# A change to a kernel

A Trainium2 kernel in Tile. Each change is traced through the code before it is run; then its result is given, and at the end why.

## The inputs

From the reference program:

~~~python
D_MODEL = 1024
BATCH = 1
SEQ = 256
DEPTH = 2
GRID_W = 64
CTX_LEN = 256
EPS = 1e-6
ROPE_BASE = 10000.0
MLA_HEADS = 8
MLA_NOPE = 64
MLA_ROPE = 32
MLA_V = 64
MLA_Q_RANK = 256
MLA_KV_RANK = 128
Q_BLOCK = 128
RET_HEADS = 4
RET_DK = 64
RET_DV = 128
RET_CHUNK = 128
GLA_HEADS = 4
GLA_DK = 64
GLA_DV = 128
GLA_GATE_RANK = 16
GLA_TAU = 16.0
GLA_CHUNK = 64
N_BRANCH = 3
BRANCH_W = 512
D_FF = 2816
N_EXPERTS = 8
TOP_K = 2
N_DENSE = (DEPTH + 1) // 2
N_MOE = DEPTH // 2
IN_SPLITS = (
    MLA_Q_RANK, MLA_KV_RANK, MLA_ROPE,
    RET_HEADS * RET_DK, RET_HEADS * RET_DK, RET_HEADS * RET_DV, RET_HEADS * RET_DV,
    GLA_HEADS * GLA_DK, GLA_HEADS * GLA_DK, GLA_HEADS * GLA_DV, GLA_HEADS * GLA_DV,
    2 * GLA_GATE_RANK,
    N_BRANCH * D_MODEL,
)
IN_TOTAL = sum(IN_SPLITS)
kernel_name = 'hybrid_mla_retnet_gla_moe_prefix_dit'
~~~

The reference program's inputs, by name, type and shape:

~~~text
x: float32 [1, 256, 1024]
c: float32 [1, 1024]
ctx: float32 [1, 256, 1024]
c_ctx: float32 [1024]
mod_w: float32 [2, 1024, 6144]
mod_b: float32 [2, 6144]
norm1_w: float32 [2, 1024]
norm2_w: float32 [2, 1024]
w_in: float32 [2, 1024, 6592]
mla_q_norm: float32 [2, 256]
mla_w_uq: float32 [2, 256, 768]
mla_kv_norm: float32 [2, 128]
mla_w_ukv: float32 [2, 128, 1024]
ret_decay_logit: float32 [2, 2, 4]
ret_norm_w: float32 [2, 512]
gla_w_gate: float32 [2, 2, 16, 256]
gla_b_gate: float32 [2, 2, 256]
gla_norm_w: float32 [2, 512]
w_branch: float32 [2, 3, 512, 1024]
w_out: float32 [2, 1024, 1024]
ffn_w_gate: float32 [1, 1024, 2816]
ffn_w_up: float32 [1, 1024, 2816]
ffn_w_down: float32 [1, 2816, 1024]
moe_router: float32 [1, 1024, 8]
moe_w_gate: float32 [1, 8, 1024, 2816]
moe_w_up: float32 [1, 8, 1024, 2816]
moe_w_down: float32 [1, 8, 2816, 1024]
final_norm_w: float32 [1024]
~~~

## The kernel

This version passes the check below. Parts that the changes do not touch are left out, as marked.

~~~python
from contextlib import ExitStack
import numpy as np
import concourse.bass as bass
import concourse.tile as tile
from concourse import mybir
F32 = mybir.dt.float32
F32R = mybir.dt.float32r
I32 = mybir.dt.int32
AF = mybir.ActivationFunctionType
OP = mybir.AluOpType
AX = mybir.AxisListType.X
D = 1024
KT = D // 128
CTX = 256
NT = 4
EPS = 1e-6
GRID_W = 64
IN_TOTAL = 6592
C_CQ, C_RQ, C_RK, C_RV, C_RG, C_GQ, C_GK, C_GV, C_GR, C_GZ, C_BG = (
    0, 416, 672, 928, 1440, 1952, 2208, 2464, 2976, 3488, 3520)
FF = 2816
NFT = FF // 128
NE = 8
MLA_SCALE = 96.0 ** -0.5
S1 = ((3, 2, 2), 5, 9)
S2 = ((16, 1, 1), 6, 1)
PARTS = {"S": (32,), "L": (64,), "M": (64, 32), "H": (128,), "B": (128, 32)}
KINDS = "LMSBMLMS"
SLOTS = {k: sum(v) for k, v in PARTS.items()}
OVER = "H"
GROUPS = [(0, 8), (8, 8), (16, 6)]
UNITS = [(p, g) for ps in ((0,), (1,), (2, 3), (4,), (5,), (6,), (7,)) for g in range(3) for p in ps]
AHEAD = 2
MODS = 16
GLUE = 100000
PACE = 2.05, 1.7, 1.65
def _constants():
# ... lines 38 to 40 left out
    def put(name, a):
        a = np.asarray(a, f).reshape(128, -1)
        off[name] = (sum(c.shape[1] for c in cols), a.shape[1])
        cols.append(a)
    put("ident", np.eye(128))
    def angles(pos, half):
        inv = (f(10000.0) ** (-np.arange(half, dtype=f) / f(half))).astype(f)
        ang = pos.astype(f)[:, None] * inv[None, :]
        return np.cos(ang).astype(f), np.sin(ang).astype(f)
# ... lines 50 to 53 left out
        cc, sc = angles(pos % GRID_W, 8)
# ... lines 55 to 68 left out
    same = (s_ // 64) == blk
    def rng(lo, hi):
        return ((s_ > lo) & (s_ <= hi)).astype(f)
# ... lines 72 to 74 left out
    def rng2(lo, hi):
        return ((s_ >= lo) & (s_ < hi)).astype(f)
    c = blk * 64 + 32
    bwd = [rng2(i_, 128), rng2(0, i_), rng2(i_, c) - rng2(c, i_),
           np.where(i_ < 64, rng2(i_, 64), rng2(64, i_))]
    put("gm0", np.concatenate(fwd, 1) / 16.0)
    put("gm1", np.concatenate(bwd, 1) / 16.0)
    put("mfb", np.concatenate([np.where(same, (i_ >= s_), 1.0), same & (i_ <= s_)], 1))
    put("upper", s_ < i_)
    put("iota", np.broadcast_to(1 + np.arange(128), (128, 128)))
    put("iota64", np.broadcast_to(65 + np.arange(128) % 32, (128, 128)))
    put("iota128", np.broadcast_to(129 + np.arange(128) % 32, (128, 128)))
    e = np.arange(8)
    put("place", np.broadcast_to(e, (128, 8)))
    put("tie", np.broadcast_to(7 - np.arange(7), (128, 7)))
    rank = np.empty(7)
    rank[sorted(range(7), key=lambda j: -SLOTS[KINDS[j + 1]])] = np.arange(7)
    put("rankat", np.broadcast_to(rank, (128, 7)))
    put("cap", np.broadcast_to([SLOTS[c] for c in KINDS], (128, 8)))
    put("elt", np.broadcast_to((e[None, :] < e[:, None]).reshape(1, 64), (128, 64)))
    return np.ascontiguousarray(np.concatenate(cols, 1)), off
CST, COFF = _constants()
class Cols:
    def __init__(s, t, c0):
        s.t, s.c0 = t, c0
    def __getitem__(s, i):
        p, n, c = i
        return s.t[p, n, c.start - s.c0:(512 if c.stop is None else c.stop) - s.c0]
class Kern:
    def __init__(s, tc, A, out):
        s.tc, s.nc, s.A, s.out = tc, tc.nc, A, out
        s.n = 0
        s.nw, s.every = 0, 0
        s.wq = None
        s.queue, s.last_mm = [], None
    def t(s, pool, shape, dt=F32, tag=None, bufs=None):
        s.n += 1
        kw = {} if bufs is None else {"bufs": bufs}
        return pool.tile(list(shape), dt, name=f"{tag}_{s.n}", tag=tag, **kw)
    def ps(s, tag):
        return s.t(s.pp, [128, 512], F32, tag, s.psb[tag])
    def cst(s, name, shape=None):
        return s.cm[name]
    def consts(s, pool, names):
        o0 = COFF[names[0]][0]
        o1 = sum(COFF[names[-1]])
        c = s.t(pool, [128, o1 - o0], F32, "c_" + names[0], 1)
        s.nc.gpsimd.dma_start(c, s.A["cst"][:, o0:o1])
        for n in names:
            o, w = COFF[n]
            s.cm[n] = c[:, o - o0:o - o0 + w]
    def region(s, name, **kw):
        return s.tc.tile_pool(name=f"{name}{s.n}", bufs=1, reuse_waits="tile", **kw)
    def load(s, out, in_):
        s.last = s.nc.sync.dma_start(out, in_).ins
    def copy(s, eng, out, in_):
        if eng == "a":
            s.nc.scalar.copy(out, in_)
        else:
            s.nc.vector.tensor_copy(out, in_)
    def split(s, hi, lo, src):
        h = s.nc.scalar.copy(hi, src)
        l = s.nc.vector.tensor_tensor(lo, src, hi.bitcast(F32), OP.subtract)
        return h.ins, l.ins
    def weight(s, src, scale=None, more=None):
        a, b0 = src.shape[1], src.shape[2]
        b = b0 + (0 if more is None else more.shape[2])
        hi = s.t(s.ring, [128, a, b], F32R, "wh", s.rb[1])
        lo = s.t(s.ring, [128, a, b], F32R, "wl", s.rb[2])
        st = -(-a // s.rp)
        for k in range(0, a, st):
            n = min(st, a - k)
            raw = s.t(s.ring, [128, n, b], F32, "raw", s.rb[0])
            s.load(raw[:, :, :b0], src[:, k:k + n])
            if more is not None:
                s.load(raw[:, :, b0:], more[:, k:k + n])
            if scale is None:
                s.split(hi[:, k:k + n], lo[:, k:k + n], raw)
            else:
                for j in range(n):
                    f = scale[:, k + j:k + j + 1]
                    s.nc.scalar.mul(hi[:, k + j], raw[:, j], f)
                    s.nc.vector.scalar_tensor_tensor(lo[:, k + j], raw[:, j], f, hi[:, k + j].bitcast(F32),
                                                     OP.mult, OP.subtract)
        return hi, lo
    def mm3(s, ps, l, r, first, last):
        m = s.nc.tensor.matmul
        m(ps, l[0], r[0], start=first, stop=False)
        m(ps, l[0], r[1], start=False, stop=False)
        s.last_mm = m(ps, l[1], r[0], start=False, stop=last).ins
    def mmw(s, ps, items, first, last, wleft):
        m = s.nc.tensor.matmul
        ops = []
        for l, r in items:
            ops.append((l[0], r[0]))
            ops.append((l[0], r[1]) if wleft else (l[1], r[0]))
        for l, r in items:
            ops.append((l[1], r[0]) if wleft else (l[0], r[1]))
        for i, (l, r) in enumerate(ops):
            s.last_mm = m(ps, l, r, start=first and i == 0, stop=last and i == len(ops) - 1).ins
    def later(s, n, f):
        s.queue.append([n, f])
    def step(s):
        for e in s.queue:
            e[0] -= 1
        s.flush(0)
    def flush(s, n=99):
        due = [f for k, f in s.queue if k <= n]
        s.queue = [e for e in s.queue if e[0] > n]
        for f in due:
            with s.tc.issue_after(s.last_mm):
                f()
    def side_by_side(s, ops):
        last = None
        for args, kw in ops:
            with ExitStack() as es:
                if last is not None:
                    es.enter_context(s.tc.issue_after(last))
                    es.enter_context(s.tc.high_priority(offset=GLUE))
                last = s.nc.tensor.matmul(*args, **kw).ins
    def rsqrt(s, out, v, n):
        s.nc.vector.tensor_scalar(v, v, EPS, None, OP.add)
        s.nc.gpsimd.tensor_tensor(out, v, s.mhalf[:, :n], OP.pow)
    def small(s, n, tag="sm"):
        return s.t(s.cp, [128, n], F32, f"{tag}{n}", 6)
    def start(s):
        nc, A = s.nc, s.A
        cp = s.cp
        s.cm = {}
        s.consts(cp, ["ident", "sel2"])
        s.ident = s.cst("ident")
        s.vrow = {}
        s.nrow = 0
        s.vcol = cp.tile([128, 72], F32, name="vcol")
        s.vectors(nc.scalar, ("c", "c_ctx"))
        th = s.t(s.sb, [128, 512], F32, "th", 4)[:, :16]
        nc.scalar.activation(th, s.vcol[:, 0:16], AF.Tanh, scale=0.5)
        nc.vector.scalar_tensor_tensor(th, th, 1.0, s.vcol[:, 0:16], OP.add, OP.mult)
        s.cond = cp.tile([128, KT, 2], F32, name="cond")
# ... lines 214 to 217 left out
        s.mhalf = cp.tile([128, 8], F32, name="mhalf")
        nc.gpsimd.memset(s.mhalf, -0.5)
        s.one = cp.tile([128, 1], F32, name="one")
        nc.gpsimd.memset(s.one, 1.0)
        s.vectors(nc.scalar, ("norm1_w", "norm2_w"))
    def vectors(s, q, names):
        nc = s.nc
        rows = s.t(s.sb, [128, 128], F32, "t2", s.nt2)
        r0 = s.nrow
        for name in names:
# ... lines 228 to 240 left out
    def head_norms(s):
        s.vectors(s.nc.gpsimd, ("mla_q_norm", "mla_kv_norm", "ret_norm_w", "gla_norm_w"))
        s.hn = s.cp.tile([128, 16], F32, name="hn")
        r0 = s.vrow["ret_norm_w"][0]
        s.nc.vector.tensor_scalar(s.hn, s.vcol[:, r0:r0 + 16], 0.5, None, OP.mult)
    def vc(s, name, l, per):
        r = s.vrow[name][0] + l * per
        return s.vcol[:, r:r + per]
    def mod_start(s):
        nc = s.nc
        rows = s.t(s.sb, [96, 128], F32, "t2", s.nt2)
        nc.scalar.dma_start(rows, s.A["mod_b"].rearrange("l (r p) -> (l r) p", p=128))
        ps = s.ps("tr")
        nc.tensor.transpose(ps[:, :96], rows, s.ident[:96, :96])
        s.bcol = s.cp.tile([128, 2, 48], F32, name="bcol")
        nc.vector.tensor_copy(s.bcol, ps[:, :96].rearrange("p (l r) -> p l r", l=2))
        s.modc = [s.cp.tile([128, 48, 2], F32, name=f"modc{l}") for l in range(2)]
        nc.gpsimd.memset(s.modc[1], 0.0)
        s.mdone, s.mchain, s.mrun = (0, 0), s.mod_chain(), True
    def mod_load(s, raw, l, c, n):
        s.load(raw, s.A["mod_w"][l].rearrange("(k p) c -> p k c", p=128)[:, :, c * 128:(c + n) * 128])
        return l, c, n, raw
    def mod_mm(s, l, c, n, raw):
        nc = s.nc
        ps = s.ps("mm")
        w = n * 128
        for k in range(KT):
            j = 32 * (k % 4)
            nc.tensor.matmul(ps[j:j + 32, :w], s.cond32[:, k, :], raw[:, k, :], start=(k < 4), stop=(k >= 4))
        part = s.t(s.sb, [128, 512], F32, "t2", s.nt2)
        nc.scalar.copy(part[:, :w], ps[:, :w])
        return l, c, n, part
    def mod_fin(s, l, c, n, part):
        nc = s.nc
        pt = s.ps("mm")
        for b in range(n):
            nc.tensor.matmul(pt[:, 2 * b:2 * b + 2], part[:, b * 128:(b + 1) * 128], s.cst("sel2"),
                             start=True, stop=True)
        nc.vector.tensor_tensor(s.modc[l][:, c:c + n, :], pt[:, :2 * n].rearrange("p (b s) -> p b s", b=n),
                                s.bcol[:, l, c:c + n].unsqueeze(2).to_broadcast([128, n, 2]), OP.add)
    def mod_chain(s):
        nc = s.nc
        def load(l, c, q):
            raw = s.t(s.sb, [128, 2, 512], F32, "mraw", 1)
            s.load(raw, s.A["mod_w"][l].rearrange("(k p) c -> p k c", p=128)[:, 2 * q:2 * q + 2, c * 128:c * 128 + 512])
            return raw
        def sums(acc, raw, q, m):
            for j in range(2):
                k = 2 * q + j
                for st in range(m):
                    f = s.cond[:, k, st:st + 1]
                    if k == 0:
                        nc.scalar.mul(acc[:, st], raw[:, j], f)
                    else:
                        nc.vector.scalar_tensor_tensor(acc[:, st], raw[:, j], f, acc[:, st], OP.mult, OP.add)
        def rows(acc, m):
            ps = s.ps("mm")
            w = m * 128
            for b in range(4):
                nc.tensor.matmul(ps[32 * b:32 * b + 32, :w], s.one.to_broadcast([128, 32]), acc[:, :, b * 128:(b + 1) * 128],
                                 start=True, stop=True)
            part = s.t(s.sb, [128, 512], F32, "t2", s.nt2)
            nc.scalar.copy(part[:, :w], ps[:, :w])
            return part
        def cols(l, c, part, m):
            pt = s.ps("mm")
            for st in range(m):
                nc.tensor.transpose(pt[:, st * 128:(st + 1) * 128], part[:, st * 128:(st + 1) * 128], s.ident)
            nc.vector.tensor_tensor(s.modc[l][:, c:c + 4, :m],
                                    pt[:, :m * 128].rearrange("p (s b r) -> p b s r", s=m, r=32)[:, :, :, 0],
                                    s.bcol[:, l, c:c + 4].unsqueeze(2).to_broadcast([128, 4, m]), OP.add)
            s.mdone = (l, c + 4)
        todo = [(l, c) for l in range(2) for c in range(0, 48, 4) if (l, c) >= (0, 16)]
        raw = load(*todo[0], 0)
        fin = None
        for i, (l, c) in enumerate(todo):
            m = 1 if (l, c) >= (1, 16) else 2
            yield
# ... lines 319 to 335 left out
    def tick(s):
        s.nw += 1
        if s.every and s.nw // s.every > (s.nw - 1) // s.every:
            s.trickle()
    def trickle(s):
        if s.mrun and next(s.mchain, "end") == "end":
            s.mrun = False
    def mod_until(s, l, c):
        while s.mdone < (l, c):
            next(s.mchain)
    def mod_scale(s, l, part, w, out=None, k0=0, k1=KT):
        out = s.t(s.cp, [128, KT, 2], F32, "cola", 2) if out is None else out
        n = k1 - k0
        s.nc.vector.scalar_tensor_tensor(out[:, k0:k1], s.modc[l][:, part * 8 + k0:part * 8 + k1], 1.0,
                                         w[:, k0:k1].unsqueeze(2).to_broadcast([128, n, 2]), OP.add, OP.mult)
        return out
    def mod_shift(s, l, part):
        return s.modc[l][:, part * 8:part * 8 + 8]
    def mod_rows(s, l, part, k, f=1.0, pool=None):
        nc = s.nc
        g = s.t(pool or s.rg, [128, 1024], F32, f"grow{k}", 1)
        for j in range(2):
            ps = s.ps("sc")
            for b in range(4):
                i = part * 8 + j * 4 + b
                nc.tensor.matmul(ps[:, b * 128:(b + 1) * 128], s.modc[l][:, i, k:k + 1].to_broadcast([128, 128]),
                                 s.ident, start=True, stop=True)
            nc.scalar.mul(g[:, j * 512:(j + 1) * 512], ps, f)
        return g
    def norm_xn(s, x, out):
        nc = s.nc
        v, r = s.small(1), s.small(1)
        nc.scalar.activation(out, x, AF.Square, scale=1.0 / 32.0, accum_out=v)
        s.rsqrt(r, v, 1)
        nc.vector.tensor_scalar(out, x, r, None, OP.mult)
        return r
# ... lines 372 to 376 left out
            def tile(t, x):
                if t % 2 == 0:
                    xt = s.s8(F32, (128, 2, 1024))
                    xn[t], xn[t + 1] = xt[:, 0], xt[:, 1]
                s.norm_xn(x, xn[t])
                if t == 1:
                    N.u = s.u_tiles()
                for j, n in enumerate((n1 if t == 1 else n0) if t % 2 else ()):
                    s.later(n, lambda k=2 * j: s.u_part(N.u, xn, a, b, t < 2, k))
            @staticmethod
            def rest():
                for k in range(0, KT, 2):
                    s.u_part(N.u, xn, a, b, 0, k)
        return N
    def u_tiles(s):
        return s.t(s.sb, [128, KT, 512], F32R, "uh", 1), s.t(s.sb, [128, KT, 512], F32R, "ul", 1)
# ... lines 393 to 423 left out
    def nat(s, chunks, n, act, tiles, evac):
        jobs = []
        for t in tiles:
            a, b = n(t) if callable(n) else (0, n)
            def items(c, t=t, a=a, b=b):
                hi, lo, k0, nk = c
                sl = slice(t * 128, (t + 1) * 128)
                return [((act[0][:, k0 + k, sl], act[1][:, k0 + k, sl]), (hi[:, k, a:b], lo[:, k, a:b]))
                        for k in range(nk)]
            jobs.append((lambda ps, a=a, b=b: ps[:, a:b], items, False, lambda ps, t=t: evac(t, ps)))
        s.pairs(chunks, jobs)
    def cols(s, chunks, act, c0, evac):
        jobs = []
        for m in range(4):
            a = c0(m) if callable(c0) else c0
            def items(c, m=m, a=a):
                hi, lo, k0, nk = c
                sl = slice(m * 128, (m + 1) * 128)
                return [((hi[:, k, sl], lo[:, k, sl]), (act[0][:, k0 + k, a:512], act[1][:, k0 + k, a:512]))
                        for k in range(nk)]
            jobs.append((lambda ps, a=a: ps[:, a:], items, True, lambda ps, m=m: evac(m, ps)))
        s.pairs(chunks, jobs)
    def tra(s, chunks, m0, M, act, c0, c1, ps=None):
        ps = s.ps("mm") if ps is None else ps
        kk = sum(c[3] for c in chunks)
        i = 0
        for hi, lo, k0, nk in chunks:
            s.mmw(ps[:M, c0:c1], [((hi[:, k, m0:m0 + M], lo[:, k, m0:m0 + M]),
                                   (act[0][:, k0 + k, c0:c1], act[1][:, k0 + k, c0:c1])) for k in range(nk)],
                  i == 0, i + nk == kk, True)
            i += nk
        s.tick()
        return ps
    def wcols(s, w, c0, n, scale=None, more=None):
        K = w.shape[0] // 128
        v = w.rearrange("(k p) c -> p k c", p=128)
        step = min(K, max(1, 2048 // n))
        out = []
        for k0 in range(0, K, step):
            nk = min(step, K - k0)
            hi, lo = s.weight(v[:, k0:k0 + nk, c0:c0 + n], None if scale is None else scale[:, k0:k0 + nk],
                              more=more and v[:, k0:k0 + nk, more[0]:sum(more)])
            out.append((hi, lo, k0, nk))
        return out
    def rope(s, x, nh, w, half, cos, sin):
# ... lines 469 to 483 left out
        nc.vector.tensor_tensor(x, a, b, OP.add)
    def s8(s, dt=F32, shape=(128, 4, 512)):
        return s.t(s.sb, shape, dt, "s8", s.ns8)
    def two(s, c0, dt=F32):
        if c0:
            b = s.s8(dt, (128, 2, 4, 512 - c0))
            return [Cols(b[:, i], c0) for i in range(2)]
        return [Cols(s.s8(dt), 0) for i in range(2)]
# ... lines 492 to 497 left out
        def evac(t, ps):
            qq = t in TQ
            v, r = s.small(2), s.small(2)
            j = s.t(s.sb, [128, 512], F32, "t2", s.nt2)
            if qq:
                nc.scalar.activation(j[:, :256], ps[:, 0:256], AF.Square, scale=1.0 / 16.0, accum_out=v[:, 0:1])
            nc.scalar.activation(j[:, 256:384], ps[:, 256:384], AF.Square, scale=128.0 ** -0.5,
                                 accum_out=v[:, 1:2])
            lo = 0 if qq else 1
            s.rsqrt(r[:, lo:2], v[:, lo:2], 2 - lo)
            cn = s.t(s.sb, [128, 512], F32, "t2", s.nt2)
            if qq:
                nc.vector.tensor_scalar(cn[:, 0:256], ps[:, 0:256], r[:, 0:1], None, OP.mult)
            nc.vector.tensor_scalar(cn[:, 256:384], ps[:, 256:384], r[:, 1:2], None, OP.mult)
            both = s.t(s.sb, [128, 2, 32], F32, "kr", NT)
            kr, s.gz[t] = both[:, 0:1], both[:, 1]
            s.kr[t] = kr
            nc.scalar.copy(both.rearrange("p a b -> p (a b)"), ps[:, 384:448])
            if t >= 2:
                s.rope(kr, 1, 32, 8, s.cst("mcos")[:, (t - 2) * 32:(t - 1) * 32],
                       s.cst("msin")[:, (t - 2) * 32:(t - 1) * 32])
            def rest():
                pt = s.ps("tr")
                b0 = 0 if qq else 2
                for b in range(b0, 3):
                    nc.tensor.transpose(pt[:, b * 128:(b + 1) * 128], cn[:, b * 128:(b + 1) * 128], s.ident)
                sl = slice(t * 128, (t + 1) * 128)
                s.split(s.cqh[:, b0:3, sl], s.cql[:, b0:3, sl],
                        pt[:, b0 * 128:384].rearrange("p (b q) -> p b q", q=128))
            s.later(2, rest)
        ch = s.wcols(A["w_in"][l], 0, 416, more=(C_GZ, 32))
        s.nat(ch, 448, u, range(NT), evac)
    def mla_up(s, l, TQ):
# ... lines 531 to 534 left out
        kT = [s.s8(F32, (96, 4, 512)) for _ in range(2)]
        vv = s.s8()
        def turn(n, dst, sl):
            for g in range(2):
                pt = s.ps("tr")
                for h in range(4):
                    nc.tensor.transpose(pt[:96, h * 128:(h + 1) * 128], n[:, g * 4 + h, :], s.ident)
                s.copy("v" if g else "a", dst[g][:, :, sl], pt[:96].rearrange("p (h q) -> p h q", h=4))
        for t in range(NT):
# ... lines 544 to 546 left out
            if t in TQ:
# ... lines 548 to 559 left out
                if t >= 2:
                    s.rope(qn[:, :, 64:96], 8, 32, 8, s.cst("mcos")[:, (t - 2) * 32:(t - 1) * 32],
                           s.cst("msin")[:, (t - 2) * 32:(t - 1) * 32])
                s.later(2, lambda qn=qn, sl=sl: turn(qn, qT, sl))
            kn = s.t(s.rg, [128, 8, 96], F32, "qn", 2)
# ... lines 565 to 580 left out
    def mla_attn(s, qT, kT, vv, need_ctx):
# ... lines 582 to 585 left out
        for hp in range(4):
            po = s.ps("sc")
            for q0, nk in streams:
# ... lines 589 to 596 left out
                        ps = s.ps("sc")
# ... lines 598 to 612 left out
                s.side_by_side([((po[hh * 64:hh * 64 + 64, q0 * 128:q0 * 128 + 256],
                                  vv[:, j, (hp * 2 + hh) * 64:(hp * 2 + hh + 1) * 64], pTs[hh][:, j, :]),
                                 dict(start=(j == 0), stop=(j == nk - 1)))
                                for j in range(nk) for hh in (1, 0)])
            s.split(yh[:, hp, c0:], yl[:, hp, c0:], po[:, c0:])
        return yh, yl
    def silu_gate(s, l, c, o, u, TQ):
        nc = s.nc
        def evac(t, ps):
            th = s.t(s.sb, [128, 512], F32, "th", 4)
            nc.scalar.activation(th, ps, AF.Tanh, scale=0.5)
            nc.vector.scalar_tensor_tensor(th, th, 1.0, ps, OP.add, OP.mult)
            nc.vector.tensor_tensor(o[:, t], o[:, t], th, OP.mult)
        s.nat(s.wcols(s.A["w_in"][l], c, 512), 512, u, TQ, evac)
    def ret_in(s, l, u, TQ):
        nc, A = s.nc, s.A
        qkT = s.s8()
        def evac(t, ps):
            lo = 0 if t in TQ else 256
            x = s.t(s.sb, [128, 512], F32, "t2", s.nt2)
            s.copy("a", x[:, lo:], ps[:, lo:])
            if t >= 2:
                s.rope(x.rearrange("p (h d) -> p h d", d=64), 8, 64, 32,
                       s.cst("rcos")[:, (t - 2) * 32:(t - 1) * 32], s.cst("rsin")[:, (t - 2) * 64:(t - 1) * 64])
            def rest():
                pt = s.ps("tr")
                b0 = lo // 128
                for b in range(b0, 4):
                    nc.tensor.transpose(pt[:, b * 128:(b + 1) * 128], x[:, b * 128:(b + 1) * 128], s.ident)
                s.copy("v", qkT[:, b0:, t * 128:(t + 1) * 128], pt[:, lo:].rearrange("p (b q) -> p b q", q=128))
            s.later(3, rest)
        s.nat(s.wcols(A["w_in"][l], C_RQ, 512), lambda t: (0 if t in TQ else 256, 512), u, range(NT), evac)
        return qkT
    def ret_decay(s):
        nc = s.nc
        x = s.t(s.sb, [128, 512], F32, "t2", s.nt2)[:, :16]
        src = s.A["ret_decay_logit"].rearrange("l d h -> (l d h)").unsqueeze(0).to_broadcast([128, 16])
        nc.gpsimd.dma_start(x, src)
        e = s.t(s.sb, [128, 512], F32, "t2", s.nt2)[:, :16]
        nc.scalar.activation(e, x, AF.Abs)
        nc.scalar.activation(e, e, AF.Exp, scale=-1.0)
        nc.scalar.activation(e, e, AF.Ln, bias=1.0)
        s.lg = s.cp.tile([128, 16], F32, name="rlg")
        nc.vector.scalar_tensor_tensor(s.lg, x, 0.0, e, OP.min, OP.subtract)
        s.lgn = s.cp.tile([128, 16], F32, name="rlgn")
        nc.vector.tensor_scalar(s.lgn, s.lg, -1.0, None, OP.mult)
        s.lg256 = s.cp.tile([128, 16], F32, name="rl256")
        nc.vector.tensor_scalar(s.lg256, s.lg, 256.0, None, OP.mult)
    def ret_D(s, l, h, ctx):
        nc = s.nc
        f, b = l * 8 + h, l * 8 + 4 + h
        d = s.cst("dist")
        D = s.t(s.rg, [128, 512], F32, "D", 3)
        tmp = s.t(s.sb, [128, 512], F32, "t2", s.nt2)
        if ctx:
            nc.scalar.activation(D, d, AF.Exp, bias=s.lg256[:, f:f + 1], scale=s.lg[:, f:f + 1])
# ... lines 669 to 677 left out
    def ret_core(s, l, qkT, rv, out, need_ctx):
# ... lines 679 to 681 left out
        for h in range(4):
            pr, hh = h // 2, h % 2
            if hh == 0:
                Ams = [s.t(s.rg, [128, 6, 256], F32, "retA", 2) for _ in range(2)]
                for kts, q0, ctx, o in blocks:
                    if o != 4 or not need_ctx:
                        Ds = [s.ret_D(l, h + y, ctx) for y in range(2)]
                    pss = [s.ps("sc") for _ in range(2)]
                    s.side_by_side([((pss[y][:, j * 256:(j + 1) * 256],
                                      qkT[64 * y:64 * y + 64, 2 + pr, kt * 128:(kt + 1) * 128],
                                      qkT[64 * y:64 * y + 64, pr, q0:q0 + 256]), dict(start=True, stop=True))
                                    for j, kt in enumerate(kts) for y in (1, 0)])
                    for ps, A_, D in zip(pss, Ams, Ds):
                        nc.vector.scalar_tensor_tensor(A_[:, o:o + 2].rearrange("p a b -> p (a b)"), ps, 0.125, D,
                                                       OP.mult, OP.mult)
            Am = Ams[hh]
            O = s.ps("sc")
            for t in range(T0, NT):
                srcs = [(0, 0), (1, 1)] if t < 2 else [(2, 0), (3, 1), (4, 2), (5, 3)]
                q0 = (t % 2) * 128
                for i, (a, kt) in enumerate(srcs):
                    nc.tensor.matmul(O[:, t * 128:(t + 1) * 128], Am[:, a, q0:q0 + 128],
                                     rv[:, kt, h * 128:(h + 1) * 128], start=(i == 0), stop=(i == len(srcs) - 1))
# ... lines 705 to 716 left out
    def yT(s, y, tiles):
        nc = s.nc
        yh, yl = s.two(tiles[0] * 128, F32R)
        def turn(t):
            pt = s.ps("tr")
            for b in range(4):
                nc.tensor.transpose(pt[:, b * 128:(b + 1) * 128], y[:, t, b * 128:(b + 1) * 128], s.ident)
            sl = slice(t * 128, (t + 1) * 128)
            s.split(yh[:, :, sl], yl[:, :, sl], pt.rearrange("p (b q) -> p b q", q=128))
        for i, t in enumerate(tiles):
            s.later(2 + i, lambda t=t: turn(t))
        return yh, yl
    def gla_gate(s, l):
        nc, A = s.nc, s.A
        gzw = s.s8(F32, (33, 2, 512))
        gz, wg = gzw[:, 0], gzw[:, 1]
        nc.gpsimd.memset(gz[32:33], 1.0)
        nc.gpsimd.memset(wg, 0.0)
        for d in range(2):
            nc.gpsimd.dma_start(wg[16 * d:16 * d + 16, 256 * d:256 * d + 256], A["gla_w_gate"][l, d])
        nc.gpsimd.dma_start(wg[32:33, :], A["gla_b_gate"][l].rearrange("d c -> (d c)").unsqueeze(0))
        pt = s.ps("tr")
        for t in range(NT):
            nc.tensor.transpose(pt[:32, t * 128:(t + 1) * 128], s.gz[t], s.ident)
        s.copy("a", gz[0:32], pt[0:32])
        return gzw
    def gla_in(s, l, u, TQ, gzw):
        nc, A = s.nc, s.A
        gz, wg = gzw[:, 0], gzw[:, 1]
        c0 = TQ[0] * 128
        la, e = s.s8(), s.s8()
        for t in range(NT):
            ps = s.ps("mm")
            nc.tensor.matmul(ps, gz[:, t * 128:(t + 1) * 128], wg, start=True, stop=True)
            nc.scalar.activation(e[:, t], ps, AF.Abs)
            nc.vector.tensor_scalar(la[:, t], ps, 0.0, None, OP.min)
        nc.scalar.activation(e, e, AF.Exp, scale=-1.0)
        nc.scalar.activation(e, e, AF.Ln, bias=1.0)
        nc.vector.tensor_tensor(la, la, e, OP.subtract)
        gqk = s.s8()
        def evac(m, ps):
            if m < 2:
                nc.scalar.mul(gqk[:, m, c0:], ps[:, c0:], 0.125)
            else:
                s.copy("a", gqk[:, m], ps)
        s.cols(s.wcols(A["w_in"][l], C_GQ, 512), u, lambda m: c0 if m < 2 else 0, evac)
        gv = s.s8()
        s.nat(s.wcols(A["w_in"][l], C_GV, 512), 512, u, range(NT), lambda t, ps: s.copy("a", gv[:, t], ps))
        return la, gqk, gv
    def gla_states(s):
        S = []
        for d in range(2):
            S.append([])
            for p in range(2):
                S[d].append([])
                for v in range(2):
                    x = s.t(s.rg, [128, 256], F32, f"S{d}{p}{v}", 1)
                    s.nc.gpsimd.memset(x, 0.0)
                    S[d][p].append(x)
        return S
    def gla_core(s, la, gqk, gv, out, need_ctx):
        nc = s.nc
        S = s.gla_states()
        order = {0: [0, 1, 2, 3], 1: [1, 0, 3, 2]}
        ver = [0, 0]
        seen = [0, 0]
        pre = {}
        def prep(t, d, q_on):
            r = []
            buf = s.s8(F32, (128, 2, 5, 128))
            for p in range(2):
                pa = s.ps("sc")
                w = 512 if q_on else 256
                nc.tensor.matmul(pa[:, :w], la[:, t, d * 256 + p * 128:d * 256 + (p + 1) * 128],
                                 s.cst(f"gm{d}")[:, :w], start=True, stop=True)
                ex = s.t(s.rg, [128, 5, 128], F32, "gex", 2)
                nc.scalar.activation(ex[:, :w // 128].rearrange("p a b -> p (a b)"), pa[:, :w], AF.Exp)
                sl = slice(t * 128, (t + 1) * 128)
                q, k = gqk[:, p, sl], gqk[:, 2 + p, sl]
                dec = s.t(s.sb, [128, 1], F32, "gdec", 8)
                e = 127 if d == 0 else 0
                nc.vector.tensor_copy(dec, ex[:, 0, e:e + 1])
                kk = buf[:, p, 0:2]
                qq = off = None
                if q_on:
                    nc.scalar.activation(ex[:, 4], pa[:, 256:384], AF.Exp, scale=-1.0)
                    qq = buf[:, p, 2:4]
                    nc.vector.tensor_tensor(qq, q.unsqueeze(1).to_broadcast([128, 2, 128]), ex[:, 0:3:2], OP.mult)
                    nc.vector.tensor_tensor(kk, k.unsqueeze(1).to_broadcast([128, 2, 128]), ex[:, 1:5:3], OP.mult)
                    off = buf[:, p, 4]
                    a, b = (slice(64, 128), slice(0, 64)) if d == 0 else (slice(0, 64), slice(64, 128))
                    nc.vector.tensor_tensor(off[:, a], q[:, a], ex[:, 3, a], OP.mult)
                    nc.vector.tensor_tensor(off[:, b], k[:, b], ex[:, 3, b], OP.mult)
                else:
                    nc.vector.tensor_tensor(kk[:, 0], k, ex[:, 1], OP.mult)
                r.append((qq, kk, off, dec))
            pre[t, d] = r
        def update(t, d):
            r = pre[t, d]
            pt = s.ps("tr")
            for p in range(2):
                nc.tensor.transpose(pt[:, p * 128:(p + 1) * 128], r[p][1][:, 0], s.ident)
            kn = s.t(s.rg, [128, 256], F32, "gkn", 2)
            s.copy("a", kn, pt[:, :256])
            pd = s.ps("sc")
            for p in range(2):
                nc.tensor.matmul(pd[:, p * 256:(p + 1) * 256], kn[:, p * 128:(p + 1) * 128],
                                 gv[:, t, p * 256:(p + 1) * 256], start=True, stop=True)
            o, n = S[d], seen[d]
            for p in range(2):
                old, new = o[p][n % 2], o[p][(n + 1) % 2]
# ... lines 828 to 836 left out
        def state(d):
            return None if seen[d] == 0 else [S[d][p][seen[d] % 2] for p in range(2)]
        def output(t, sts):
            am = s.t(s.rg, [128, 4, 128], F32, "gA", 1)
            v4 = lambda x: x.rearrange("p (h q) -> p h q", h=4)
            Xs = [s.ps("sc") for g in range(2)]
# ... lines 843 to 858 left out
            s.side_by_side(ops)
            for g, X in enumerate(Xs):
                ab = s.t(s.sb, [128, 512], F32, "t2", s.nt2).rearrange("p (h q) -> p h q", h=2)
                nc.vector.tensor_tensor(ab, X.rearrange("p (h q) -> p h q", h=2),
                                        s.cst("mfb").unsqueeze(1).to_broadcast([128, 2, 256]), OP.mult)
                nc.vector.tensor_tensor(am[:, g::2], ab[:, :, 0:128], ab[:, :, 128:256], OP.add)
            O = s.ps("sc")
            for p in range(2):
# ... lines 867 to 873 left out
                for h in (2 * p, 2 * p + 1):
                    nc.tensor.matmul(O[:, h * 128:(h + 1) * 128], am[:, h], gv[:, t, h * 128:(h + 1) * 128],
                                     start=False, stop=True, skip_group_check=True)
            sq = s.t(s.sb, [128, 512], F32, "t2", s.nt2)
            nc.scalar.activation(sq, O, AF.Square, scale=128.0 ** -0.5)
            v, r = s.small(4), s.small(4)
# ... lines 880 to 908 left out
    def gates(s, l, i, half, u, c0):
        ths = []
        def evac(m, ps):
            th = s.t(s.sb, [128, 512], F32, "th", 4)
            s.nc.scalar.activation(th[:, c0:], ps[:, c0:], AF.Tanh, scale=0.5)
            ths.append(th)
        s.cols(s.wcols(s.A["w_in"][l], C_BG + i * 1024 + half * 512, 512), u, c0, evac)
        return ths
    def branch(s, l, i, half, y, u, z, c0, scale, ths):
        nc, A = s.nc, s.A
        def evac(m, ps):
            th = ths[m]
            zz = z[half][:, m, c0:]
            if i == 0:
                nc.vector.scalar_tensor_tensor(zz, th[:, c0:], 1.0, ps[:, c0:], OP.add, OP.mult)
            else:
                nc.vector.scalar_tensor_tensor(th[:, c0:], th[:, c0:], 1.0, ps[:, c0:], OP.add, OP.mult)
                nc.vector.tensor_tensor(zz, zz, th[:, c0:], OP.add)
        s.cols(s.wcols(A["w_branch"][l, i], half * 512, 512, scale), y, c0, evac)
    def zsplit(s, z, c0):
        zh, zl = [], []
        for half in range(2):
            h, lo = s.two(c0, F32R)
            for m in range(4):
                s.split(h[:, m, c0:], lo[:, m, c0:], z[half][:, m, c0:])
            zh.append(h)
            zl.append(lo)
        return zh, zl
    def gated_add(s, x, ps, g, eng=None):
        tmp = s.t(s.sb, [128, 512], F32, "t2", s.nt2)
        s.nc.vector.tensor_tensor(tmp, ps, g, OP.mult)
        (eng or s.nc.vector).tensor_tensor(x, x, tmp, OP.add)
    def out_proj(s, l, z, x, g, tiles, then=None):
        A = s.A
# ... lines 943 to 947 left out
                def items(c, t=t):
                    hi, lo, k0, nk = c
                    sl = slice(t * 128, (t + 1) * 128)
                    return [((zh[k0 // 4][:, k, sl], zl[k0 // 4][:, k, sl]), (hi[:, k], lo[:, k])) for k in range(nk)]
                def evac(ps, t=t):
                    s.gated_add(x[t][:, half * 512:(half + 1) * 512], ps,
                                g[0 if t >= 2 else 1][:, half * 512:(half + 1) * 512])
                    if half and then:
                        then(t, x[t])
                jobs.append((lambda ps: ps, items, False, evac))
            s.pairs(w, jobs)
    def ffn(s, v, x, gate, between, then):
# ... lines 960 to 962 left out
        for f0, nf in [(0, 2)] + [(f, 4) for f in range(2, NFT, 4)]:
            hh, hl = s.s8(F32R), s.s8(F32R)
            for m in range(nf):
                if m % 2 == 0:
                    G = s.wcols(wg, (f0 + m) * 128, 256)
                    U = s.wcols(wu, (f0 + m) * 128, 256)
# ... lines 969 to 974 left out
                else:
                    pg = s.tra(G, o, 128, v, 0, 512)
                    pu = s.tra(U, o, 128, v, 0, 512)
                h = s.t(s.sb, [128, 512], F32, "t2", s.nt2)
                nc.scalar.activation(h, pg, AF.Silu)
                nc.vector.tensor_tensor(h, h, pu, OP.mult)
                s.split(hh[:, m], hl[:, m], h)
            W = [s.weight(dv[:, f0:f0 + nf, half * 512:(half + 1) * 512]) for half in range(2)]
            if f0 == 0:
# ... lines 984 to 998 left out
    def router(s):
        nc = s.nc
        s.bl = s.cp.tile([128, NE], F32, name="bl")
        ps = s.ps("mm")
        for k in range(KT):
            nc.tensor.matmul(ps[:, :NE], s.mb[:, k, 0:1].to_broadcast([128, 128]), s.rw[:, k], start=(k == 0),
                             stop=(k == KT - 1))
        nc.vector.tensor_copy(s.bl, ps[:, :NE])
        nc.vector.tensor_tensor(s.rw, s.rw, s.ma[:, :, 0:1].to_broadcast([128, KT, NE]), OP.mult)
# ... lines 1008 to 1011 left out
            s.lt, s.rr = s.ps("sc"), []
# ... lines 1013 to 1023 left out
        nc.scalar.activation(s.s8(F32, (128, 1024)), x, AF.Square, scale=1.0 / 32.0, accum_out=v)
        s.rsqrt(r, v, 1)
        s.rr.append(r)
    def route(s, x):
        nc, A = s.nc, s.A
        def norm(i):
            nc.scalar.mul(s.xs[i], x[2 + i], s.rr[i])
# ... lines 1031 to 1034 left out
        L = s.t(s.rg, [128, 2, NE], F32, "lg", 1)
# ... lines 1036 to 1055 left out
        pp = s.ps("sc")
        nc.tensor.matmul(pp[:, 0:16], s.cst("upper"), sel.rearrange("p i e -> p (i e)"), start=True, stop=False)
        nc.tensor.matmul(pp[:, 8:16], s.ones, sel[:, 0], start=False, stop=True)
        pc = s.ps("sc")
# ... lines 1060 to 1074 left out
    def order(s):
        nc = s.nc
        V, N = s.V, NE - 1
        with s.tc.issue_after(s.last_oh):
            nc.vector.tensor_copy(V[:, 4], s.pc[:, 0:8])
        W = s.W = s.t(s.hp, [128, 6, NE], F32, "W", 1)
        nc.vector.tensor_copy(W[:, :, 0], V[:, :, N])
        key, rank = s.small(8), s.small(8)
        at = s.t(s.rg, [128, N, N], F32, "at", 2)
# ... lines 1084 to 1087 left out
        at = s.t(s.rg, [128, N, N], F32, "at", 2)
# ... lines 1089 to 1099 left out
    def background(s):
        if s.bg and next(s.bg[0], "end") == "end":
            s.bg.pop(0)
    def finish(s):
        while s.bg:
            s.background()
    def onehots(s, part, n, first, pos, gate):
# ... lines 1107 to 1110 left out
        OHT = part["oht"] = s.t(s.rg, [128, 256], F32, f"oht{n}", {32: 4, 64: 2, 128: 1}[n])
        part["gs"] = s.t(s.rg, [128, 1], F32, f"gs{n}", 4)
        OH = part["oh"] = [s.t(s.rg, [128, 128], F32, "oh", 4) for i in range(2)]
# ... lines 1114 to 1151 left out
    def dispatch(s, st, pos, gate, kind):
        parts = st["parts"] = []
        first = 0
        for n in PARTS[kind]:
            part = dict(n=n)
            parts.append(part)
            yield from s.onehots(part, n, first, pos, gate)
            yield from s.gather(part, n)
            first += n
        st["ready"] = True
    def moe_weights(s, units, kinds, expert):
        prev, w = None, {}
        def down(wd, f0, nf):
            for f in range(f0, f0 + nf, 2):
                yield wd[:, f:f + 2]
# ... lines 1167 to 1182 left out
    def ahead(s):
        while len(s.wq) <= AHEAD:
            src = next(s.wgen, None)
            if src is None:
                break
            raw = s.t(s.ring, [128, src.shape[1], src.shape[2]], F32, "raw", s.rb[0])
            s.load(raw, src)
            s.wq.append(raw)
        return s.wq.pop(0)
    def gate_up(s, st, f0, nf):
        return (s.full_gate_up if st["parts"][0]["n"] == 128 else s.few_gate_up)(st, f0, nf)
    def few_gate_up(s, st, f0, nf):
# ... lines 1195 to 1209 left out
        for ps in pss:
            h.append([])
            for x in ps:
                t = s.t(s.sb, [128, 512], F32, "t2", s.nt2)
                s.copy("av"[eng], t[:, :w], x[:, :w])
                eng = 1 - eng
                h[-1].append(t)
        return st, f0, nf, h
    def full_gate_up(s, st, f0, nf):
# ... lines 1219 to 1224 left out
        for w in range(2):
            pss = [s.ps("mm"), s.ps("mm")]
            px = [s.ps("mm") for _ in more]
            for k0 in range(0, KT, 2):
# ... lines 1229 to 1238 left out
                if k0 % 4:
                    s.background()
            for i, (ps, r, e) in enumerate([(ps, 128, e - a) for ps, (a, e) in zip(pss, cut)] + [(ps, v, 256) for ps in px]):
                if w == 0:
                    h.append(s.t(s.sb, [128, 512], F32, "t2", s.nt2))
                    nc.scalar.activation(h[i][:r, :e], ps[:r, :e], AF.Silu)
                else:
                    nc.vector.tensor_tensor(h[i][:r, :e], h[i][:r, :e], ps[:r, :e], OP.mult)
        return st, f0, nf, h
    def hidden(s, st, f0, nf, h):
        nc = s.nc
        hbs = []
        if st["parts"][0]["n"] == 128:
            hb = s.t(s.rg, [128, 8, 128], F32, "hb128", 1)
            for b, f in enumerate(range(0, nf, 4)):
                c = min(4, nf - f)
                pt = s.ps("tr")
# ... lines 1256 to 1270 left out
        for part, hp in zip(st["parts"], h):
            n = part["n"]
            hb = s.t(s.rg, [128, 8, n], F32, f"hb{n}", 1)
            for b, x in enumerate(hp):
                pt = s.ps("tr")
                for m in range(mh):
                    nc.tensor.transpose(pt[:, m * 128:(m + 1) * 128], x[:, m * 128:(m + 1) * 128], s.ident)
                pv = pt[:, :mh * 128].rearrange("p (m c) -> p m c", c=128)
                t = s.t(s.sb, [128, 512], F32, "t2", s.nt2)[:, :256].rearrange("p (m c) -> p m c", m=4)
                nc.scalar.activation(t[:, :mh], pv[:, :, 0:64], AF.Silu)
                if n == 64:
# ... lines 1282 to 1288 left out
    def weighed(s, part, ps, out):
        for half in range(2):
            r, c = slice(64 * half, 64 * half + 64), slice(512 * half, 512 * half + 512)
            s.nc.vector.scalar_tensor_tensor(out[r], ps[r], part["gs"][r], s.gr[r, c], OP.mult, OP.mult)
        part["y"] = out
# ... lines 1294 to 1340 left out
    def combine(s, st):
        nc = s.nc
        for i in range(2):
            sl = slice(i * 128, (i + 1) * 128)
            pss = [s.ps("tr"), s.ps("tr")]
            for q, part in enumerate(st["parts"]):
                for half, ps in enumerate(pss):
                    r = slice(64 * half, 64 * half + 64)
                    kw = dict(start=(q == 0), stop=(q == len(st["parts"]) - 1))
                    if part["n"] == 128:
                        nc.tensor.matmul(ps, part["oht"][:, sl], part["y"][half], **kw)
                    else:
                        nc.tensor.matmul(ps, part["oht"][r, sl], part["y"][r], **kw)
            for half, ps in enumerate(pss):
                x = s.acc[i][:, half * 512:(half + 1) * 512]
                nc.vector.tensor_tensor(x, x, ps, OP.add)
            yield
    def last_norm(s):
        fw = s.t(s.ring, [128, 2, 1024], F32, "raw", s.rb[0])[:, 0]
        s.nc.scalar.dma_start(fw, s.A["final_norm_w"].unsqueeze(0).to_broadcast([128, 1024]))
        return fw
    def final(s, fw):
# ... lines 1363 to 1365 left out
        for i in range(2):
            v, m, r = s.small(2), s.small(1), s.small(1)
            for half in range(2):
                j = s.t(s.sb, [128, 512], F32, "t2", s.nt2)
                nc.scalar.activation(j, s.acc[i][:, half * 512:(half + 1) * 512], AF.Square, scale=1.0 / 32.0,
                                     accum_out=v[:, half:half + 1])
# ... lines 1372 to 1380 left out
                if not i:
                    nc.sync.dma_start(s.out[0, :128, :], ot[:, 0])
    def layer(s, l, u, TQ):
        c0 = TQ[0] * 128
        need_ctx = l == 0
        with s.region("mla") as s.rg:
            s.consts(s.rg, ["mcos", "msin"])
            s.mla_in(l, u, TQ)
            q, k, v = s.mla_up(l, TQ)
            y = s.mla_attn(q, k, v, need_ctx)
        def half(i, h, g=None):
            s.branch(l, i, h, y, u, z, c0, (None, s.hn[:, l * 4:l * 4 + 4], s.hn[:, 8 + l * 4:8 + l * 4 + 4])[i],
                     g or s.gates(l, i, h, u, c0))
        g = s.gates(l, 0, 0, u, c0)
        rv = s.s8()
        s.nat(s.wcols(s.A["w_in"][l], C_RV, 512), 512, u, range(NT), lambda t, ps: s.copy("a", rv[:, t], ps))
        qkT = s.ret_in(l, u, TQ)
        z = s.two(c0)
        half(0, 0, g)
        half(0, 1)
        gzw = s.gla_gate(l)
        if l == 0:
            s.ret_decay()
        with s.region("ret") as s.rg:
            s.consts(s.rg, ["dist"])
            o = s.s8()
            with s.tc.high_priority(offset=-70):
                s.ret_core(l, qkT, rv, o, need_ctx)
        s.silu_gate(l, C_RG, o, u, TQ)
        la, gqk, gv = s.gla_in(l, u, TQ, gzw)
        y = s.yT(o, TQ)
        g = s.gates(l, 1, 0, u, c0)
        half(1, 0, g)
        if need_ctx:
            half(1, 1)
        with s.region("gla") as s.rg:
            s.consts(s.rg, ["gm0", "gm1", "mfb"])
            o = s.s8()
            with s.tc.high_priority(offset=100):
                s.gla_core(la, gqk, gv, o, need_ctx)
        if not need_ctx:
            half(1, 1)
        s.silu_gate(l, C_GR, o, u, TQ)
        y = s.yT(o, TQ)
        g = s.gates(l, 2, 0, u, c0)
        half(2, 0, g)
        half(2, 1)
        return s.zsplit(z, c0)
    def run(s):
        tc, nc, A = s.tc, s.nc, s.A
        es = ExitStack()
        s.cp = es.enter_context(tc.tile_pool(name="const", bufs=1))
        s.es = es
        with es, ExitStack() as s.pes:
            s.banks(mm=3, tr=2, sc=3)
            s.phase1()
            s.phase2()
    def banks(s, **n):
        s.pes.close()
        s.psb = n
        s.pp = s.pes.enter_context(s.tc.tile_pool(name=f"ps{s.n}", bufs=1, space=bass.MemoryType.PSUM,
                                                  reuse_waits="tile"))
    def pools(s, name, rb, nt2, ns8):
        es = ExitStack()
        def pool(n):
            return es.enter_context(s.tc.tile_pool(name=n + name, bufs=1, reuse_waits="tile"))
        if name == "1":
            s.sb, s.ring = pool("sb"), pool("ring")
        else:
            s.ring, s.sb = pool("ring"), pool("sb")
        s.rb, s.nt2, s.ns8, s.rp = rb, nt2, ns8, 2 if name == "1" else 1
        return es
    def phase1(s):
        nc, A = s.nc, s.A
        with s.pools("1", *S1):
# ... lines 1456 to 1463 left out
            for c in range(0, KT + 4, 2):
                if c < KT:
                    new = [s.mod_mm(*s.mod_load(s.s8(F32, (128, KT, 256)), 0, p + c, 2)) for p in (0, 8)]
                if 2 <= c <= KT:
                    for x in pend:
# ... lines 1469 to 1475 left out
            s.rw = s.cp.tile([128, KT, NE], F32, name="rw")
            nc.gpsimd.dma_start(s.rw, A["moe_router"][0].rearrange("(k p) e -> p k e", p=128))
            s.every = PACE[0]
            with s.region("mod") as s.mp:
                with s.tc.issue_after(s.last):
                    s.consts(s.cp, ["rcos", "rsin"])
                    z = s.layer(0, u, list(range(NT)))
                s.xp = s.es.enter_context(s.tc.tile_pool(name="xres", bufs=1, side="right", reuse_waits="tile"))
                with s.region("ffn") as s.rg:
# ... lines 1485 to 1493 left out
                    def gate():
                        s.mod_until(0, 48)
                        return [s.mod_rows(0, 5, k) for k in range(2)]
                    def then(t, xt):
                        if t == 0:
                            s.mod_until(1, MODS)
                            a = s.mod_scale(1, 1, s.vc("norm1_w", 1, 8))
                            s.nn = s.norms(a, s.mod_shift(1, 0), (2, 2, 3, 3), (2, 2, 3, 3))
                        s.nn.tile(t, xt)
                    s.ffn(n.u, x, gate, n.rest, then)
                    u = s.nn.u
            with s.region("mod") as s.mp:
# ... lines 1506 to 1508 left out
                s.hq = s.es.enter_context(s.tc.tile_pool(name="route", bufs=1, side="right", reuse_waits="tile"))
                s.consts(s.hq, ["upper", "iota", "iota64", "iota128", "place", "tie", "rankat", "cap", "elt"])
                s.ones = s.t(s.hq, [128, 128], F32, "ones", 1)
                nc.gpsimd.memset(s.ones, 1.0)
                with s.region("out") as s.rg:
# ... lines 1514 to 1517 left out
                    s.router()
                    s.gr = s.mod_rows(1, 5, 0, pool=s.hq)
                    s.out_proj(1, z, x, g, [2, 3], s.logits)
        s.x, s.every = x, 0
    def phase2(s):
        nc, A = s.nc, s.A
        x = s.x
        with s.region("hold", side="right") as s.hp:
            s.moe(x)
    def load_ctx(s, x):
        xt = s.s8(F32, (128, 2, 1024))
        s.load(xt, s.A["ctx"][0].rearrange("(t p) c -> p t c", p=128))
        x[0], x[1] = xt[:, 0], xt[:, 1]
    def load_x(s, pool=None):
        x = {}
        s.load_ctx(x)
        xt = s.s8(F32, (128, 2, 1024)) if pool is None else s.t(pool, [128, 2, 1024], F32, "xres", 1)
        s.load(xt, s.A["x"][0].rearrange("(t p) c -> p t c", p=128))
        x[2], x[3] = xt[:, 0], xt[:, 1]
        return x
    def norm_all(s, x, tiles):
        xn = {}
        for t in tiles:
            if t % 2 == 0:
                xt = s.s8(F32, (128, 2, 1024))
            xn[t] = xt[:, t % 2]
            s.norm_xn(x[t], xn[t])
        return xn
    def moe(s, x):
# ... lines 1547 to 1550 left out
        with s.pools("2", *S2), s.region("moe") as s.rg:
            s.route(x)
            sts, first = {}, {}
            for i, (p, g) in reversed(list(enumerate(UNITS))):
                first[p] = i
            def start(p):
                sts[p] = {}
                W, c = (s.V, NE - 1) if p == 0 else (s.W, p)
                s.bg.append(s.dispatch(sts[p], W[:, 2:4, c:c + 1], W[:, 0:2, c:c + 1], KINDS[p]))
# ... lines 1560 to 1567 left out
            with s.tc.manual_schedule(engines={mybir.EngineType.PE}):
                for i, (p, g) in enumerate(UNITS):
                    for q in range(1, NE):
                        if max(first[q] - 2, 0) == i:
# ... lines 1572 to 1586 left out
        W = s.W
        nc.vector.tensor_tensor(W[:, 4], W[:, 4], s.cst("cap"), OP.subtract)
        nc.vector.tensor_scalar(W[:, 4], W[:, 4], 0.0, None, OP.max)
        nc.vector.tensor_tensor(W[:, 2:4], W[:, 2:4], s.cst("cap").unsqueeze(1).to_broadcast([128, 2, NE]),
                                OP.subtract)
        over = s.t(s.hp, [128, 1], F32, "over", 1)
# ... lines 1593 to 1597 left out
        def value(i, hi, why):
            return nc.values_load(ci[0:1, i, 0:1], min_val=0, max_val=hi, skip_runtime_bounds_check_because=why)
# ... lines 1600 to 1625 left out
_INS = ['x', 'c', 'ctx', 'c_ctx', 'mod_w', 'mod_b', 'norm1_w', 'norm2_w', 'w_in', 'mla_q_norm', 'mla_w_uq',
# ... lines 1627 to 1629 left out
def kernel(**inputs):
# ... lines 1631 to 1634 left out
    for name in _INS + ["cst"]:
        a = CST if name == "cst" else np.ascontiguousarray(inputs[name])
        if name == "c":
            a = a.reshape(-1)
        arrays[f"in_{name}_dram"] = a
        A[name] = nc.dram_tensor(f"in_{name}_dram", a.shape, mybir.dt.from_np(a.dtype), kind="ExternalInput").ap()
    out = nc.dram_tensor("out_0_dram", (1, 256, 1024), F32, kind="ExternalOutput").ap()
# ... lines 1642 to 1646 left out
~~~

## The check

Each version is built for the chip and then run in the instruction-level simulator with its race detector on. The run must end, and the outputs must be finite and agree with the reference within bounds. A version can fail by a data race, a semaphore race, a deadlock, NaN or inf, wrong values, a read of memory that it has not written, or a refusal by the build. The simulator fills memory that was never written with NaN and refuses most reads of bytes that still belong to an earlier tile. Tile gives a tile its slot at its first write; tiles of one tag take their slots in the order in which the code first writes them, while other ready work may be reordered; a deadlock over slots is found when the kernel is built.

## Change 1, to the kernel above

~~~diff
--- before.py
+++ after.py
@@ -115,10 +115,10 @@
         return s.t(s.pp, [128, 512], F32, tag, s.psb[tag])
     def cst(s, name, shape=None):
         return s.cm[name]
-    def consts(s, pool, names):
+    def consts(s, pool, names, dt=F32):
         o0 = COFF[names[0]][0]
         o1 = sum(COFF[names[-1]])
-        c = s.t(pool, [128, o1 - o0], F32, "c_" + names[0], 1)
+        c = s.t(pool, [128, o1 - o0], dt, "c_" + names[0], 1)
         s.nc.gpsimd.dma_start(c, s.A["cst"][:, o0:o1])
         for n in names:
             o, w = COFF[n]
@@ -784,11 +784,14 @@
         def prep(t, d, q_on):
             r = []
             buf = s.s8(F32, (128, 2, 5, 128))
+            ls = s.t(s.sb, [128, 2, 256], F32R, "t2", s.nt2)
+            s.split(ls[:, 0], ls[:, 1], la[:, t, d * 256:(d + 1) * 256])
             for p in range(2):
                 pa = s.ps("sc")
                 w = 512 if q_on else 256
-                nc.tensor.matmul(pa[:, :w], la[:, t, d * 256 + p * 128:d * 256 + (p + 1) * 128],
-                                 s.cst(f"gm{d}")[:, :w], start=True, stop=True)
+                for i in range(2):
+                    nc.tensor.matmul(pa[:, :w], ls[:, i, p * 128:(p + 1) * 128], s.cst(f"gm{d}")[:, :w],
+                                     start=(i == 0), stop=(i == 1))
                 ex = s.t(s.rg, [128, 5, 128], F32, "gex", 2)
                 nc.scalar.activation(ex[:, :w // 128].rearrange("p a b -> p (a b)"), pa[:, :w], AF.Exp)
                 sl = slice(t * 128, (t + 1) * 128)
@@ -1414,7 +1417,8 @@
         if need_ctx:
             half(1, 1)
         with s.region("gla") as s.rg:
-            s.consts(s.rg, ["gm0", "gm1", "mfb"])
+            s.consts(s.rg, ["gm0", "gm1"], F32R)
+            s.consts(s.rg, ["mfb"])
             o = s.s8()
             with s.tc.high_priority(offset=100):
                 s.gla_core(la, gqk, gv, o, need_ctx)
~~~

### Trace

1. The diff, hunk by hunk.
 - `consts` gains `dt=F32`. The tile under tag `"c_" + names[0]` takes `dt`. The DMA stays `s.nc.gpsimd.dma_start(c, s.A["cst"][:, o0:o1])`.
 - `prep` in `gla_core` gains `ls`, a [128, 2, 256] F32R tile under tag `t2` in `s.sb` with `s.nt2` slots. One `s.split` fills it from `la[:, t, d*256:(d+1)*256]`.
 - The single F32 matmul into `pa[:, :w]` (tag `sc`, a PSUM bank) becomes two, with `ls[:, i, p*128:(p+1)*128]` stationary, `start` at i=0 and `stop` at i=1.
 - `layer` loads `gm0` and `gm1` as F32R under tag `c_gm0`, and `mfb` as F32 under its own tag `c_mfb`.

2. Callers of `consts`. The printed calls with two positional arguments keep F32 through the default. Only `s.consts(s.rg, ["gm0", "gm1"], F32R)` passes a type. `o0 = COFF["gm0"][0]` and `o1 = sum(COFF["gm1"])`. The `put` lines place `gm0`, `gm1` and `mfb` in succession, so the range covers exactly the first two. For `["mfb"]`, `o0` is its offset and `o1` its end, 256 columns. Each loop stores `c[:, o - o0:o - o0 + w]` under its name, so `s.cm["gm0"]`, `s.cm["gm1"]` and `s.cm["mfb"]` are all set before `gla_core`.

3. Space. `cst("gm0")[:, :512]` was already taken, and `bwd` concatenates four blocks of 128, so each mask is 512 wide. The old tile was (512+512+256)*4 = 5120 bytes per partition; the new ones are 4096 + 1024 = 5120. `ls` takes 2*256*4 = 2048 bytes, the same as a [128,512] F32 `t2` tile, so the `t2` slot size does not grow. No growth; closed.

4. Is the DMA into an F32R tile legal? Source `A["cst"]` is F32 in DRAM and the destination is F32R. The Trainium skill, on the DMA page "DMA: Bandwidth & Descriptors", says that a float32r destination always casts and that casting belongs to SWDGE, the GpSimd queue. The line issues from `s.nc.gpsimd`, so the cast is allowed and the bytes arrive rounded rather than as a raw view. The values: `gm1` is 0/1/-1 combinations of `rng2` divided by 16, so 0 and ±1/16, single-bit mantissas. Any rounding leaves them exact. `gm0` comes from `fwd`, partly left out, also divided by 16, built beside the 0/1 helper `rng`; its exact list is not printed.

5. Is the `split` legal on slices of one tile? `h = scalar.copy(ls[:,0], src)` writes F32R, then `vector.tensor_tensor(ls[:,1], src, ls[:,0].bitcast(F32), subtract)`. `weight` already calls `split` with slices such as `hi[:, k:k + n]`, so the operand is an access pattern of the same kind. Shapes: `ls[:, 0]` is [128,256], and `la[:, t, d*256:(d+1)*256]` is [128,256] from the [128,4,512] `s8` tile. First trip t=0, d=0: columns 0..255; for d=1: 256..511, in range. Both Vector inputs are in SBUF and start at partition 0, so no different-quadrant case arises. The read of `ls[:,0]` on VectorE follows a ScalarE write of the same tile; Tile tracks that dependence and puts in the wait.

6. Do the matmul operands match what they replace? The old stationary was `la[:, t, d*256 + p*128 : d*256 + (p+1)*128]`. With p=0 the new is `ls[:, i, 0:128]`, which came from `la` columns d*256..d*256+127; p=1 gives `ls[:, i, 128:256]`, from d*256+128..d*256+255. Same columns. Both operands are F32R, as in `mm3` and `mmw`, so no mixed F32/F32R pair. K=128, M=128, N=512 or 256: at most 512 fp32 columns, one bank.

7. Accumulation. i=0 has `start=True, stop=False`; i=1 has `start=False, stop=True`. `pa` is a whole bank of its own ([128,512] F32 is 2 KiB), and no other group is open in it. The PSUM page of the Trainium skill says the first matmul clears the written bits of the bank and overwrites, and one without the flag adds where the bit is set. The second covers exactly the same `[:, :w]`, so hi*gm + lo*gm results. When `q_on` is false, w=256, and only `ex` blocks 0 and 1 are produced; the reads in that branch are `ex[:, 0, e]` and `ex[:, 1]`. Nothing unwritten is read through the changed lines.

8. Precision. lo is the rounded remainder of la after hi, so hi+lo keeps about twice the F32R significand of `la`. With exact mask entries the sums come close to the earlier F32 result. Three products are not needed, because the mask has no low part. The exponentials see errors far smaller than with a single F32R pass. Could `la` produce NaN or inf in the remainder? `la` is min(x,0) minus log(1+exp(-|x|)), finite, so hi is finite and lo small.

9. Can the extra `t2` tile deadlock? S1 gives five slots. Trip: `ls` is first written by ScalarE and last read by the p=1, i=1 matmul. Between these the code writes no other `t2` tile: the p-loop writes `pa` (`sc`), `ex` (`gex`), `dec` (`gdec`) and `buf` (`s8`). So one slot is held only within one `prep`. A chain tile `part` from `mod_chain` may stay live across `gla_core`, taking about one slot; `output` uses two `ab` tiles and `sq`, each finished soon after. A later `t2` tile needs an earlier one's release, and the release of `ls` needs only a `pa` bank.

10. That bank question: p=0 and p=1 each take an `sc` bank out of three; `pa` is released by its Exp reads, which need `ex` (two slots) freed by Vector work in the same trip. These do not wait on any later `t2`, so no circle shows. `buf`'s first write still comes at the first `kk` or `qq` product, in the same order among `s8` tiles as before. The caller's order of `prep`, `update` and `output` is left out; any order of whole calls keeps the point above.

11. Earlier lifetime of `la`: its last reads move from TensorE to the split's two engines. Tile's release depends on all accessors, so its `s8` slot cannot be reused early. The left-out lines of `gla_core` might also read `gm` masks; the printed `output` reads only `mfb`, still F32.

12. Weighing. The riskiest new access is the F32R mask tile feeding the matmul; it is closed by the GpSimd issue, which casts, and by masks exact in any rounding. Next is the `t2` slot, closed by a lifetime inside one `prep`. No data race, unwritten read, space growth or wrong column was found. Forecast: the version should pass, with a small residue for the lines left out.

Verdict before the run: it passes the check (chance of passing: 88 in 100).

### Result

The version passed the check. It also gave the right result on a Trainium2 chip.

## Why change 1 passed

A near version deadlocked:

~~~text
DeadlockException: Deadlock detected!
Tile s8_771_3727 (needed by I-3736, InstTensorTensor from kernel.py::808) is waiting for a slot of tag 's8' of pool 'sb1' (bufs=9); all of that tag's slots are held by s8_452_1883, s8_453_1884, s8_579_2623, s8_580_2624, s8_581_2627, s8_599_2770, s8_684_3408, s8_751_3653, s8_761_3690.
Tile sc_788_3795 (needed by I-3796, InstMatmult from kernel.py::794) is waiting for a slot of tag 'sc' of pool 'ps0' (bufs=3); all of that tag's slots are held by sc_779_3753, sc_780_3754, sc_783_3777.
[cut]
~~~

From that version to this one:

~~~diff
--- before.py
+++ after.py
@@ -754,7 +754,4 @@
         nc.scalar.activation(e, e, AF.Ln, bias=1.0)
         nc.vector.tensor_tensor(la, la, e, OP.subtract)
-        la2 = s.s8(F32R), s.s8(F32R)
-        s.split(*la2, la)
-        la = la2
         gqk = s.s8()
         def evac(m, ps):
@@ -788,10 +785,12 @@
             r = []
             buf = s.s8(F32, (128, 2, 5, 128))
+            ls = s.t(s.sb, [128, 2, 256], F32R, "t2", s.nt2)
+            s.split(ls[:, 0], ls[:, 1], la[:, t, d * 256:(d + 1) * 256])
             for p in range(2):
                 pa = s.ps("sc")
                 w = 512 if q_on else 256
-                for i, x in enumerate(la):
-                    nc.tensor.matmul(pa[:, :w], x[:, t, d * 256 + p * 128:d * 256 + (p + 1) * 128],
-                                     s.cst(f"gm{d}")[:, :w], start=(i == 0), stop=(i == 1))
+                for i in range(2):
+                    nc.tensor.matmul(pa[:, :w], ls[:, i, p * 128:(p + 1) * 128], s.cst(f"gm{d}")[:, :w],
+                                     start=(i == 0), stop=(i == 1))
                 ex = s.t(s.rg, [128, 5, 128], F32, "gex", 2)
                 nc.scalar.activation(ex[:, :w // 128].rearrange("p a b -> p (a b)"), pa[:, :w], AF.Exp)
~~~

The place most easily broken was the slot count of tag `s8`, nine in `S1 = ((3, 2, 2), 5, 9)`. The near version split the whole of `la` with `la2 = s.s8(F32R), s.s8(F32R)`. That pair must live until the last `prep` matmul reads it, while the original `la` needs no slot after the split. So it holds one `s8` slot more than the passing code through `gla_core`.

The message shows the effect: all nine `s8` slots are held, and `s8_771_3727`, needed by an `InstTensorTensor`, waits. Counted from the header of the second hunk, line 808 of the near version is the `qq` product of `prep`, so that tile is a `buf`. An `sc` tile, the `pa` of the `prep` matmul at line 794, also waits with all three `sc` slots held. The rest of the cycle is cut, so the message as shown does not say what keeps each holder from being released.

The passing version takes its split from another tag: `ls = s.t(s.sb, [128, 2, 256], F32R, "t2", s.nt2)`. It is 2*256*4 = 2048 bytes, no larger than a [128, 512] F32 `t2` tile, and is last read by the p=1 matmul of the same `prep`. `la` keeps its single `s8` slot, as before the change. The deciding rule, from the message and the stated Tile behaviour: a tile waits for a slot of its own tag, and a circle of such waits stops the build.

The trace in hindsight. Steps 9 and 10 decided it: the new tile is a short-lived `t2` slot and the order of `s8` first writes is unchanged. The passing build settles the doubt over `t2` and `sc` slots, though the caller of `prep` and `mod_chain` are partly left out, so steps 9 and 10 rested on them.

Step 2's "succession" is true: `put("gm0")`, `put("gm1")`, `put("mfb")` are consecutive, so its ranges hold. 

Step 4 left the entries of `gm0` unprinted, and step 8 assumed them exact; the passing comparison shows only that the result is within bounds. The trace did not count how many `s8` tiles are live, the margin the near version exceeded.

To carry over. When a change adds a split copy of a long-lived tile, count the slots of its tag held until the copy's last reader; a copy made per use in a tag of short-lived tiles adds no long hold.
